# A change to a kernel

A Trainium2 kernel in Tile. Each change is traced through the code before it is run; then its result is given, and at the end why.

## The inputs

From the reference program:

~~~python
D_MODEL = 1024
BATCH = 1
SEQ = 1024
DEPTH = 2
N_EVEN = (DEPTH + 1) // 2
N_ODD = DEPTH // 2
HG_HEADS = 4
HG_DK = 128
HG_DV = 128
HG_WIDTH = HG_HEADS * HG_DK
HG_CHUNK = 32
CV_CH = D_MODEL - HG_HEADS * HG_DV
CV_K = 31
IN_COLS = 4 * HG_WIDTH + 2 * CV_CH
POOL_WINDOWS = (2, 4, 8, 16)
POOL_GROUPS = len(POOL_WINDOWS)
POOL_CH = D_MODEL // POOL_GROUPS
MEM_LEN = 256
XA_HEADS = 4
XA_DH = D_MODEL // XA_HEADS
D_FF = -(-(8 * D_MODEL) // (3 * 256)) * 256
ALPHA = (2 * DEPTH) ** 0.25
BETA = (8 * DEPTH) ** -0.25
LN_EPS = 1e-5
RMS_EPS = 1e-6
kernel_name = "hgrn2_conformer_pool_hybrid_deepnorm"
_drawn_inputs = setup_inputs
def setup_inputs(seed: int = 0) -> dict:
    key = jax.random.key(seed)
    ks = jax.random.split(key, 32)
    f32 = jnp.float32
    nrm = lambda k, shape, scale: jax.random.normal(k, shape, f32) * scale
    gain = lambda k, shape: 1.0 + 0.02 * jax.random.normal(k, shape, f32)
    bias = lambda k, shape: 0.02 * jax.random.normal(k, shape, f32)
    d = D_MODEL
    return {
        "x": jax.random.normal(ks[0], (BATCH, SEQ, d), f32),
        "mem": jax.random.normal(ks[1], (BATCH, MEM_LEN, d), f32),
        "lb_param": nrm(ks[2], (DEPTH + 1, HG_WIDTH), 0.1),
        "mem_ln_g": gain(ks[3], (d,)),
        "mem_ln_b": bias(ks[4], (d,)),
        "ab_w_in": nrm(ks[5], (N_EVEN, d, IN_COLS), d ** -0.5),
        "hg_norm_g": gain(ks[6], (N_EVEN, HG_HEADS * HG_DV)),
        "cv_w": nrm(ks[7], (N_EVEN, CV_K, 1, CV_CH), CV_K ** -0.5),
        "cv_b": bias(ks[8], (N_EVEN, CV_CH)),
        "cv_ln_g": gain(ks[9], (N_EVEN, CV_CH)),
        "cv_ln_b": bias(ks[10], (N_EVEN, CV_CH)),
        "ab_w_out": nrm(ks[11], (N_EVEN, d, d), BETA * d ** -0.5),
        "pool_w": nrm(ks[12], (N_ODD, POOL_GROUPS, POOL_CH, POOL_CH), BETA * POOL_CH ** -0.5),
        "pool_scale": gain(ks[13], (N_ODD, d)),
        "ln_mix_g": gain(ks[14], (DEPTH, d)),
        "ln_mix_b": bias(ks[15], (DEPTH, d)),
        "xa_wq": nrm(ks[16], (DEPTH, d, d), d ** -0.5),
        "xa_wk": nrm(ks[17], (DEPTH, d, d), d ** -0.5),
        "xa_wv": nrm(ks[18], (DEPTH, d, d), d ** -0.5),
        "xa_wo": nrm(ks[19], (DEPTH, d, d), BETA * d ** -0.5),
        "ln_xa_g": gain(ks[20], (DEPTH, d)),
        "ln_xa_b": bias(ks[21], (DEPTH, d)),
        "ffn_wg": nrm(ks[22], (DEPTH, d, D_FF), d ** -0.5),
        "ffn_wu": nrm(ks[23], (DEPTH, d, D_FF), d ** -0.5),
        "ffn_wd": nrm(ks[24], (DEPTH, D_FF, d), BETA * D_FF ** -0.5),
        "ln_ffn_g": gain(ks[25], (DEPTH, d)),
        "ln_ffn_b": bias(ks[26], (DEPTH, d)),
    }
def setup_inputs(seed=0):
    import zlib
    import numpy as np
    out = dict(_drawn_inputs(seed))
    spreads = {}
    factors = {'lb_param': 6.198,
     'mem_ln_g': 8.0,
     'mem_ln_b': 5.569,
     'hg_norm_g': 8.0,
     'cv_b': 8.0,
     'cv_ln_g': 8.0,
     'cv_ln_b': 8.0,
     'pool_scale': 8.0}
    for name, (base, spread) in spreads.items():
        noise = np.random.default_rng([zlib.crc32(name.encode()), seed]).standard_normal(out[name].shape)
        drawn = base * np.exp(spread * noise) if base else spread * noise
        out[name] = __import__('jax').numpy.asarray(drawn.astype(out[name].dtype))
    for name, factor in factors.items():
        out[name] = (out[name] * factor).astype(out[name].dtype)
    return out
~~~

## The kernel

This version passes the check below. Parts that the changes do not touch are left out, as marked.

~~~python
from contextlib import ExitStack
import concourse.bass as bass
import concourse.tile as tile
from concourse import mybir
from concourse._compat import with_exitstack
F32 = mybir.dt.float32
F32R = mybir.dt.float32r
BF16 = mybir.dt.bfloat16
U32 = mybir.dt.uint32
AF = mybir.ActivationFunctionType
ALU = mybir.AluOpType
AX = mybir.AxisListType
P = 128
S = 1024
D = 1024
DC = D // P
NT = S // P
FF = 2816
NFF = FF // P
HF = NFF // 2
MEM = 256
HEADS = 4
CH = 32
CVK = 31
DEPTH = 2
ALPHA = (2 * DEPTH) ** 0.25
LN_EPS = 1e-5
RMS_EPS = 1e-6
SM_SCALE = (D // HEADS) ** -0.5
POOL_WINDOWS = (2, 4, 8, 16)
DOWN = ((1, 0, "B11", 0), (5, 3, "T1", 1), (7, 5, "T3", 3), (6, 4, "T2", None),
        (3, 6, "B22", None), (4, 2, "T4", 2), (2, 1, "B21", None))
C_LB = 0
C_HG = C_LB + 12
C_CVW = C_HG + 4
C_CVB = C_CVW + 4 * CVK
C_CLG = C_CVB + 4
C_CLB = C_CLG + 4
C_END = C_CLB + 4
K_ID = 0
K_CAUSAL = K_ID + P
K_CHUNK = K_CAUSAL + P
K_PREV = K_CHUNK + 4
K_BAND = K_PREV + 4 * 16
K_END = K_BAND + 4 * 2 * P
class Weights:
    def __init__(self, k):
        self.k = k
        self.items = []
        self.pos = self.loaded = self.split = 0
        self.split_ahead = 1
        self.lo_engine = ("vector",)
    def add(self, src, shape, scale=None, raw=False, page=False):
        self.items.append(dict(src=src, shape=shape, scale=scale, keep=raw or page, page=page))
    def load(self):
        k, it = self.k, self.items[self.loaded]
        if it["page"]:
            it["raw"] = k.page(f"wp{self.loaded}", it["shape"])
        else:
            it["raw"] = k.raw.tile([P] + it["shape"], F32, tag="raw", name=f"raw{self.loaded}")
        k.nc.sync.dma_start(it["raw"], it["src"])
        self.loaded += 1
    def split_next(self):
# ... lines 64 to 70 left out
            k.nc.vector.tensor_tensor(r4, r4, it["scale"](), op=ALU.mult)
# ... lines 72 to 77 left out
        self.split += 1
    def ahead(self, n_split, n_dma):
        while self.split < min(len(self.items), self.pos + n_split):
            if self.loaded <= self.split:
                self.load()
            self.split_next()
        while self.loaded < min(len(self.items), self.pos + n_dma):
            self.load()
    def take(self):
        self.ahead(1, 1)
        it = self.items[self.pos]
        self.pos += 1
        self.ahead(self.split_ahead, self.split_ahead + 3)
        return it.pop("raw") if it["keep"] else (it.pop("hi"), it.pop("lo"))
class Kern:
    def __init__(self, ctx, tc, a):
        self.tc, self.nc, self.a = tc, tc.nc, a
        nc = self.nc
        self.pool = ctx.enter_context(tc.tile_pool(name="pages", bufs=a["n_pages"]))
        self.raw = ctx.enter_context(tc.tile_pool(name="rawp", bufs=4))
        dram = ctx.enter_context(tc.tile_pool(name="dram", bufs=1, space=bass.MemoryType.DRAM))
        self.xD = [dram.tile([P, D], F32, name=f"xD{t}") for t in range(NT)]
        self.hD = [dram.tile([7, P, min(2, HF - c), 512], F32, name=f"hD{c}") for c in range(0, HF, 2)]
        self.memT = [dram.tile([P, 4, MEM], F32, name=f"memT{q}") for q in range(2)]
        self.tmp = ctx.enter_context(tc.tile_pool(name="tmp", bufs=4))
        self.small = ctx.enter_context(tc.tile_pool(name="small", bufs=16))
        self.cst = ctx.enter_context(tc.tile_pool(name="cst", bufs=1))
        self.psum = ctx.enter_context(tc.tile_pool(name="psum", bufs=8, space=bass.MemoryType.PSUM))
# ... lines 106 to 112 left out
    def page(self, name, shape, dt=F32):
        self.n += 1
        return self.pool.tile([P] + shape, dt, tag="pg", name=f"{name}_{self.n}")
    def t2(self, name, shape, dt=F32, tag="t2", bufs=4):
        self.n += 1
        return self.tmp.tile([P] + shape, dt, tag=tag, bufs=bufs, name=f"{name}_{self.n}")
    def sm(self, name, n):
        self.n += 1
        return self.small.tile([P, n], F32, tag="sm", name=f"{name}_{self.n}")
    def ps(self, name, shape=(512,)):
        self.n += 1
        return self.psum.tile([P] + list(shape), F32, tag="ps", name=f"{name}_{self.n}")
    @staticmethod
    def _step(q, n):
        while q and n > 0:
            try:
                next(q[0])
                n -= 1
            except StopIteration:
                q.pop(0)
    def pump(self, n=1, n2=1):
        self._step(self.bg3, 1)
        for i, (q, c) in enumerate(((self.bg, n), (self.bg2, n2))):
            self.credit[i] += c
            k = int(self.credit[i])
            self.credit[i] -= k
            self._step(q, k)
    def drain(self):
        while self.bg or self.bg2:
            self.pump()
    def mm3(self, out, lh, ll, rh, rl, start, stop):
        mm = self.nc.tensor.matmul
        mm(out, ll, rh, start=start, stop=False)
        mm(out, lh, rl, start=False, stop=False)
        mm(out, lh, rh, start=False, stop=stop)
    def split(self, hi, lo, src, lo_engine="vector"):
        self.nc.scalar.copy(hi, src)
        getattr(self.nc, lo_engine).tensor_tensor(lo, src, hi.bitcast(F32), op=ALU.subtract)
    def ln_params(self, g, b, n=D):
        nc = self.nc
        gt, bt = self.page("lng", [n]), self.page("lnb", [n])
        nc.sync.dma_start(gt, g.unsqueeze(0).broadcast_to([P, n]))
        nc.sync.dma_start(bt, b.unsqueeze(0).broadcast_to([P, n]))
        return gt, bt
    def rstd(self, out, var, eps):
        nc = self.nc
        nc.gpsimd.tensor_scalar(out, var, 1.0, eps, op0=ALU.mult, op1=ALU.add)
        nc.gpsimd.tensor_tensor(out, out, self.mhalf, op=ALU.pow)
    def ln_stats(self, parts, eps=LN_EPS):
        nc = self.nc
        st = self.sm("st", 6 * len(parts))
        mv = self.sm("mv", 3)
        for i, p in enumerate(parts):
            nc.vector.bn_stats(st[:, 6 * i:6 * i + 6], p)
        nc.vector.bn_aggr(mv[:, 0:2], st.rearrange("p (a b) -> p a b", b=6))
        self.rstd(mv[:, 2:3], mv[:, 1:2], eps)
        return mv
    def add_res(self, x, ps, eh, first=True, acc=None):
        sl = x[:, eh * 512:eh * 512 + 512]
        acc = None if acc is None else acc[:, eh:eh + 1]
        if first or acc is not None:
            self.nc.vector.scalar_tensor_tensor(sl, sl, ALPHA if first else 1.0, ps, op0=ALU.mult, op1=ALU.add, accum_out=acc)
        else:
            self.nc.vector.tensor_tensor(sl, sl, ps, op=ALU.add)
    def ln_a(self, x, st):
        nc = self.nc
        nc.vector.tensor_scalar(st[:, 2:3], st[:, 0:1], st[:, 1:2], -1.0 / D, op0=ALU.add, op1=ALU.mult)
        nc.scalar.activation(self.sq, x, AF.Square, bias=st[:, 2:3], accum_out=st[:, 3:4])
        nc.gpsimd.tensor_scalar(st[:, 3:4], st[:, 3:4], 1.0 / D, LN_EPS, op0=ALU.mult, op1=ALU.add)
        nc.gpsimd.tensor_tensor(st[:, 4:5], st[:, 3:4], self.mhalf, op=ALU.pow)
    def ln_b(self, x, st, gb):
        nc = self.nc
        nc.vector.scalar_tensor_tensor(x, x, st[:, 2:3], gb[0], op0=ALU.add, op1=ALU.mult)
        nc.vector.scalar_tensor_tensor(x, x, st[:, 4:5], gb[1], op0=ALU.mult, op1=ALU.add)
    def transpose(self, out, x):
        self.nc.tensor.transpose(out, x, self.ident)
    def consts(self):
        nc, a = self.nc, self.a
        self.par = self.cst.tile([P, C_END], F32, name="par")
        nc.sync.dma_start(self.par, a["par"])
        self.kc = self.cst.tile([P, K_BAND], F32, name="kc")
# ... lines 194 to 196 left out
        self.prev = self.kc[:, K_PREV:K_PREV + 64].rearrange("p (a b) -> p a b", b=16)
        self.chmask = self.kc[:, K_CHUNK:K_CHUNK + 4]
        self.mhalf_t = self.cst.tile([P, 1], F32, name="mhalf_t")
        nc.gpsimd.memset(self.mhalf_t, -0.5)
        self.mhalf = self.mhalf_t[:, 0:1]
        self.sq = self.cst.tile([P, D], BF16, name="sq")
    def lower_bound(self):
        nc = self.nc
        lbp = self.par[:, C_LB:C_LB + 12]
        lbt = self.cst.tile([P, 32], F32, name="lbt")
# ... lines 207 to 218 left out
    def load_xT(self):
# ... lines 220 to 231 left out
        for h in range(2):
            for raw in raws[h]:
                hi, lo = self.page("xh", [2, 512], F32R), self.page("xl", [2, 512], F32R)
                self.split(hi, lo, raw)
                self.XH[h].append(hi)
                self.XL[h].append(lo)
            if h == 0:
                self.w.split_next()
    def xT_of(self, h, kc):
        return self.XH[h][kc // 2][:, kc % 2, :], self.XL[h][kc // 2][:, kc % 2, :]
    def proj(self, banks, halves=(0, 1), pump=(1.3, 0.6), w=None):
        wh, wl = w or self.w.take()
        for kc in range(DC):
            for h in halves:
                xh, xl = self.xT_of(h, kc)
                self.mm3(banks[h], wh[:, kc, :], wl[:, kc, :], xh, xl, kc == 0, kc == DC - 1)
            self.pump(*pump)
    def conv_taps(self, g, u):
        nc = self.nc
        acc = self.cacc[g] = self.page("cacc", [S])
        w = self.par[:, C_CVW + g * CVK:C_CVW + (g + 1) * CVK]
        nc.vector.tensor_scalar(acc, u, w[:, CVK - 1:CVK], self.par[:, C_CVB + g:C_CVB + g + 1],
                                op0=ALU.mult, op1=ALU.add)
        yield
        for s in range(1, CVK):
            j = CVK - 1 - s
            nc.vector.scalar_tensor_tensor(acc[:, s:], u[:, :S - s], w[:, j:j + 1], acc[:, s:],
                                           op0=ALU.mult, op1=ALU.add)
            yield
    def conv_norm(self):
        nc = self.nc
        live = {}
        uh = ul = None
        for t in range(NT + 2):
            if t < NT:
# ... lines 267 to 269 left out
                mv = self.ln_stats([pt])
                live[t] = self.t2("cvn", [512])
                yield
                nc.vector.tensor_scalar(live[t], pt, mv[:, 0:1], mv[:, 2:3], op0=ALU.subtract, op1=ALU.mult)
            yield
            if t >= 2:
                un = live.pop(t - 2)
                pb = self.ps("cvb", (4, P))
                for g in range(4):
                    self.transpose(pb[:, g, :], un[:, g * P:(g + 1) * P])
                us = self.t2("us", [4, P])
                for g in range(4):
                    nc.scalar.activation(us[:, g, :], pb[:, g, :], AF.Silu, bias=self.par[:, C_CLB + g:C_CLB + g + 1],
                                         scale=self.par[:, C_CLG + g:C_CLG + g + 1])
                if t % 2 == 0:
                    uh, ul = self.page("uh", [2, 4, P], F32R), self.page("ul", [2, 4, P], F32R)
                    self.UT.append((uh, ul))
                self.split(uh[:, t % 2], ul[:, t % 2], us)
            yield
    def hgrn_gates(self, h, f, r):
        nc = self.nc
# ... lines 291 to 294 left out
        ke = self.page("ke", [S])
        dec = self.t2("dec", [S // CH], tag="dec", bufs=2)
        r += [b, kt, ke, dec]
        for i in range(2):
            nc.scalar.activation(b[:, i * 512:i * 512 + 512], f[i], AF.Sigmoid)
            nc.scalar.activation(sn[:, i * 512:i * 512 + 512], f[i], AF.Sigmoid, scale=-1.0)
        yield
        nc.scalar.activation(b, b, AF.Ln, bias=lb, scale=oml)
        yield
        yield
        nc.vector.tensor_tensor_scan(b, self.rmask, b, initial=0.0, op0=ALU.mult, op1=ALU.add)
        yield
        b3 = b.rearrange("p (n c) -> p n c", c=CH)
        nc.scalar.activation(dec, b3[:, :, CH - 1], AF.Exp)
        nc.scalar.activation(kt, b, AF.Exp, scale=-1.0)
        nc.vector.tensor_tensor(ke.rearrange("p (n c) -> p n c", c=CH), b3[:, :, CH - 1:CH].broadcast_to([P, S // CH, CH]), b3,
                                op=ALU.subtract)
        yield
        nc.scalar.activation(b, b, AF.Exp)
        nc.vector.scalar_tensor_tensor(kt, sn, oml, kt, op0=ALU.mult, op1=ALU.mult)
        yield
        nc.scalar.activation(ke, ke, AF.Exp)
        yield
        nc.vector.scalar_tensor_tensor(ke, sn, oml, ke, op0=ALU.mult, op1=ALU.mult)
    def hgrn_core(self, h, qt, kt, ke, dec, vf, sg):
        nc = self.nc
        oT = [None, None]
        sst = [self.szero]
        live = {}
        def stage_a(t):
            tk = slice(t * P, (t + 1) * P)
            pa = self.ps("hga")
            self.transpose(pa[:, 0:P], vf[:, tk])
            self.transpose(pa[:, P:2 * P], ke[:, tk])
            nc.tensor.matmul(pa[:, 2 * P:3 * P], kt[:, tk], qt[:, tk], start=True, stop=True)
            vk = self.t2("vk", [2 * P], tag="vk")
            nc.scalar.copy(vk, pa[:, 0:2 * P])
            vm = self.t2("vm", [4, P])
            for c in range(4):
                nc.scalar.activation(vm[:, c, :], pa[:, 0:P], AF.Copy, scale=self.chmask[:, c:c + 1])
            sc = self.smb[t % 3]
            nc.vector.copy_predicated(sc, self.causal, pa[:, 2 * P:3 * P])
            live[t] = (vk, vm, sc)
        def stage_b(t):
            vk, vm, sc = live[t]
            pd = self.ps("hgd")
            nc.tensor.matmul(pd, vk[:, P:2 * P], vm.rearrange("p a b -> p (a b)"), start=True, stop=True)
            for c in range(4):
                n = 4 * t + c
                if n == S // CH - 1:
                    break
                new = self.ssp.tile([P, P], F32, tag="st", name=f"state{h}_{n}")
                nc.vector.scalar_tensor_tensor(new, sst[n], dec[:, n:n + 1], pd[:, c * P:(c + 1) * P],
                                               op0=ALU.mult, op1=ALU.add)
                sst.append(new)
        def stage_c(t):
            vk, vm, sc = live.pop(t)
            po = self.ps("hgo")
            nc.tensor.matmul(po[:, 0:P], sc, vk[:, 0:P], start=True, stop=False)
            for c in range(4):
                o = t * P + c * CH
                nc.tensor.matmul(po[c * CH:(c + 1) * CH, 0:P], qt[:, o:o + CH], sst[4 * t + c],
                                 start=False, stop=True, tile_position=(0, c * CH))
            ss = self.sm("ss", 2)
            on = self.t2("on", [P], tag="on")
            nc.scalar.activation(on, po[:, 0:P], AF.Square, accum_out=ss[:, 0:1])
            nc.gpsimd.tensor_scalar(ss[:, 1:2], ss[:, 0:1], 1.0 / P, RMS_EPS, op0=ALU.mult, op1=ALU.add)
            nc.gpsimd.tensor_tensor(ss[:, 1:2], ss[:, 1:2], self.mhalf, op=ALU.pow)
            nc.scalar.activation(on, po[:, 0:P], AF.Copy, scale=ss[:, 1:2])
            live[(t, "o")] = on
        def stage_d(t):
            on = live.pop((t, "o"))
            i, j = divmod(t, 4)
            if j == 0:
                oT[i] = self.ps("hgt")
            self.transpose(oT[i][:, j * P:(j + 1) * P], on)
            if j == 3:
                sl = slice(i * 512, i * 512 + 512)
                of = self.t2("of", [512])
                nc.vector.scalar_tensor_tensor(of, oT[i], self.par[:, C_HG + h:C_HG + h + 1], sg[:, sl],
                                               op0=ALU.mult, op1=ALU.mult)
                if i == 0:
                    self.YH[h], self.YL[h] = self.page("oh", [S], F32R), self.page("ol", [S], F32R)
                self.split(self.YH[h][:, sl], self.YL[h][:, sl], of)
        for t in range(NT + 3):
            if t < NT:
                stage_a(t)
                yield
            if 1 <= t < NT + 1:
                stage_b(t - 1)
                yield
            if 2 <= t < NT + 2:
                stage_c(t - 2)
                yield
            if t >= 3:
                stage_d(t - 3)
                yield
    def mixer0(self):
        nc = self.nc
        self.YH, self.YL, self.UT = [None] * 4, [None] * 4, []
        self.cacc = [None] * 4
        self.load_xT()
        self.ssp = self.ctx0.enter_context(self.tc.tile_pool(name="ssp", bufs=10))
        self.smb = []
        for i in range(3):
            self.smb.append(self.ssp.tile([P, P], F32, tag=f"sc{i}", bufs=1, name=f"sc{i}"))
            nc.gpsimd.memset(self.smb[i], 0.0)
        self.szero = self.ssp.tile([P, P], F32, tag="sz", bufs=1, name="szero")
        nc.gpsimd.memset(self.szero, 0.0)
        self.rmask = self.ssp.tile([P, S], BF16, tag="rm", bufs=1, name="rmask")
        nc.gpsimd.memset(self.rmask, 1.0)
        nc.gpsimd.memset(self.rmask.rearrange("p (n c) -> p n c", c=CH)[:, :, 0:1], 0.0)
        for g in range(4):
            bk = [self.ps("gate"), self.ps("gate")]
            ba = [self.ps("a"), self.ps("a")]
            if g == 0:
                w2 = [self.w.take() for _ in range(2)]
                for h in range(2):
                    self.proj(bk, (h,), w=w2[0])
                    self.proj(ba, (h,), w=w2[1])
            else:
                self.proj(bk, pump=(1, 1))
            sig = self.page("sig", [S])
            for i in range(2):
                nc.scalar.activation(sig[:, i * 512:i * 512 + 512], bk[i], AF.Sigmoid)
            if g:
                self.proj(ba, pump=(1, 1))
            for i in range(2):
                sl = slice(i * 512, i * 512 + 512)
                nc.vector.tensor_tensor(sig[:, sl], ba[i], sig[:, sl], op=ALU.mult)
            self.bg2.append(self.conv_taps(g, sig))
            if g == 1:
                self.lower_bound()
                self.bg.append(self.mem_prep())
        self.w.lo_engine = ("vector",)
        for h in range(4):
            f = [self.ps("f"), self.ps("f")]
            self.proj(f)
            r = []
            self.bg3.append(self.hgrn_gates(h, f, r))
            q = [self.ps("q"), self.ps("q")]
            self.proj(q)
            self._step(self.bg3, 100)
            eb, kt, ke, dec = r
            for i in range(2):
                sl = slice(i * 512, i * 512 + 512)
                nc.vector.tensor_tensor(eb[:, sl], q[i], eb[:, sl], op=ALU.mult)
            v = [self.ps("v"), self.ps("v")]
            self.proj(v)
            vf = self.page("vf", [S])
            for i in range(2):
                nc.scalar.copy(vf[:, i * 512:i * 512 + 512], v[i])
            gg = [self.ps("g"), self.ps("g")]
            self.proj(gg)
            sg = self.page("sg", [S])
            for i in range(2):
                nc.scalar.activation(sg[:, i * 512:i * 512 + 512], gg[i], AF.Silu)
            self.bg.append(self.hgrn_core(h, eb, kt, ke, dec, vf, sg))
    def mixer0_out(self):
        gb = self.ln_params(self.a["ln_mix_g"][0], self.a["ln_mix_b"][0])
        self.x = []
        def load():
            t = len(self.x)
            if t < NT:
                self.x.append(self.page("x", [D]))
                self.nc.sync.dma_start(self.x[t], self.a["x"][t * P:(t + 1) * P, :])
        load()
        load()
        st = []
        self.w.split_ahead = 2
        for eh in range(2):
            wo = [self.w.take() for _ in range(4)]
            for t in range(NT):
                while len(self.UT) < t // 2 + 1 or (self.bg and t == 0):
                    self.pump()
                tk = slice(t * P, (t + 1) * P)
                load()
                po = self.ps("po")
                for kc in range(8):
                    wh, wl = wo[kc // 2]
                    yh, yl = (self.YH[kc][:, tk], self.YL[kc][:, tk]) if kc < 4 else [
                        u[:, t % 2, kc - 4, :] for u in self.UT[t // 2]]
                    self.mm3(po, yh, yl, wh[:, kc % 2, :], wl[:, kc % 2, :],
                             kc == 0, kc == 7)
                    self.pump(1, 1)
                if eh == 0:
                    st.append(self.sm("lst", 5))
                self.add_res(self.x[t], po, eh, acc=st[t])
                if eh == 1:
                    self.ln_a(self.x[t], st[t])
                    if t:
                        self.ln_b(self.x[t - 1], st[t - 1], gb)
                    if t == 4:
                        self.w.ahead(3, 5)
        self.w.ahead(4, 6)
        self.ln_b(self.x[-1], st[-1], gb)
    def mem_prep(self):
        nc = self.nc
        gb = self.ln_params(self.a["mem_ln_g"], self.a["mem_ln_b"])
        mt = [self.page("mem", [D]) for _ in range(2)]
        for i in range(2):
            nc.sync.dma_start(mt[i], self.a["mem"][i * P:(i + 1) * P, :])
        yield
        mv = []
        for i in range(2):
            mv.append(self.ln_stats([mt[i][:, 0:512], mt[i][:, 512:1024]]))
            yield
        for i in range(2):
            nc.vector.scalar_tensor_tensor(mt[i], mt[i], mv[i][:, 0:1], gb[0], op0=ALU.subtract, op1=ALU.mult)
            yield
            nc.vector.scalar_tensor_tensor(mt[i], mt[i], mv[i][:, 2:3], gb[1], op0=ALU.mult, op1=ALU.add)
            yield
        for _ in range(4):
            yield
        for q in range(2):
            mf = self.page("mf", [4, MEM])
            for r in range(2):
                pt = self.ps("mt", (2, MEM))
                for j in range(2):
                    dc = q * 4 + r * 2 + j
                    for i in range(2):
                        self.transpose(pt[:, j, i * P:(i + 1) * P], mt[i][:, dc * P:(dc + 1) * P])
                nc.scalar.copy(mf[:, 2 * r:2 * r + 2, :], pt)
                yield
            nc.sync.dma_start(self.memT[q], mf)
    def mem_load(self):
        self.M = [self.w.take() for _ in range(2)]
    def mem_proj(self, H, L):
        for jc in range(8):
            if jc % 4 == 0:
                H.append(self.page("kh", [4, MEM], F32R))
                L.append(self.page("kl", [4, MEM], F32R))
            wh, wl = self.w.take()
            pk = self.ps("pk", (MEM,))
            for kc in range(DC):
                mh, ml = self.M[kc // 4]
                self.mm3(pk, wh[:, kc, :], wl[:, kc, :], mh[:, kc % 4, :], ml[:, kc % 4, :], kc == 0, kc == DC - 1)
                if kc == DC - 1:
                    self.split(H[-1][:, jc % 4, :], L[-1][:, jc % 4, :], pk)
                yield
    def mem_k(self):
        self.KH, self.KL = [], []
        self.mem_load()
        yield from self.mem_proj(self.KH, self.KL)
    def mem_v(self, load):
        self.VH, self.VL = [], []
        if load:
            self.mem_load()
        yield from self.mem_proj(self.VH, self.VL)
        self.M = None
    def build_A(self):
        KH, KL = self.KH, self.KL
        self.w.split_ahead = 2
        self.w.lo_engine = ("vector", "gpsimd")
        self.AH, self.AL = [], []
        for dc in range(DC):
            wh, wl = self.w.take()
            hi, lo = self.page("ah", [D], F32R), self.page("al", [D], F32R)
            for hp in range(2):
                pa = self.ps("pa")
                for hh in range(2):
                    for j in range(2):
                        jc = (hp * 2 + hh) * 2 + j
                        self.mm3(pa[:, hh * MEM:(hh + 1) * MEM], wh[:, jc, :], wl[:, jc, :],
                                 KH[jc // 4][:, jc % 4, :], KL[jc // 4][:, jc % 4, :], j == 0, j == 1)
                sl = slice(hp * 512, hp * 512 + 512)
                self.split(hi[:, sl], lo[:, sl], pa)
            self.AH.append(hi)
            self.AL.append(lo)
    def tok_T(self, x):
        hi, lo = self.page("th", [8, P], F32R), self.page("tl", [8, P], F32R)
        for q in range(2):
            pt = self.ps("pt", (4, P))
            for j in range(4):
                c = 4 * q + j
                self.transpose(pt[:, j, :], x[:, c * P:(c + 1) * P])
            self.split(hi[:, 4 * q:4 * q + 4, :], lo[:, 4 * q:4 * q + 4, :], pt)
        return hi, lo
    def softmax(self, ps2):
        nc = self.nc
        p = self.page("p", [HEADS, MEM])
        mx, nb, sm, rs = self.sm("mx", 4), self.sm("nb", 4), self.sm("sums", 4), self.sm("rs", 4)
        for i in range(2):
            nc.vector.tensor_reduce(mx[:, 2 * i:2 * i + 2], ps2[i].rearrange("p (a b) -> p a b", b=MEM), axis=AX.X, op=ALU.max)
        nc.vector.tensor_scalar(nb, mx, -SM_SCALE, 0.0, op0=ALU.mult, op1=ALU.add)
        for h in range(HEADS):
            nc.scalar.activation(p[:, h, :], ps2[h // 2][:, (h % 2) * MEM:(h % 2 + 1) * MEM], AF.Exp,
                                 bias=nb[:, h:h + 1], scale=SM_SCALE, accum_out=sm[:, h:h + 1])
        nc.vector.reciprocal(rs, sm)
        for h in range(HEADS):
            nc.vector.tensor_scalar(p[:, h, :], p[:, h, :], rs[:, h:h + 1], None, op0=ALU.mult)
        return p
    def attn_scores(self):
        self.Pm = []
        nxt = self.tok_T(self.x[0])
        for t in range(NT):
            th, tl = nxt
            if t + 1 < NT:
                nxt = self.tok_T(self.x[t + 1])
            sc = [self.ps("s"), self.ps("s")]
            for n in range(2):
                sl = slice(n * 512, n * 512 + 512)
                for dc in range(DC):
                    self.mm3(sc[n], th[:, dc, :], tl[:, dc, :], self.AH[dc][:, sl], self.AL[dc][:, sl], dc == 0, dc == DC - 1)
            self.Pm.append(self.softmax(sc))
        del self.AH, self.AL
    def build_VWo(self):
        VH, VL = self.VH, self.VL
        self.w.split_ahead = 3
        self.VWH, self.VWL = [], []
        for h in range(HEADS):
            if h == 3:
                self.w.split_ahead = 1
            wo = [self.w.take() for _ in range(2)]
            for mc in range(2):
                hi, lo = self.page("vh", [D], F32R), self.page("vl", [D], F32R)
                for n in range(2):
                    sl = slice(n * 512, n * 512 + 512)
                    pv = self.ps("pv")
                    for j in range(2):
                        jc = 2 * h + j
                        m = slice(mc * P, (mc + 1) * P)
                        self.mm3(pv, VH[jc // 4][:, jc % 4, m], VL[jc // 4][:, jc % 4, m], wo[j][0][:, sl], wo[j][1][:, sl],
                                 j == 0, j == 1)
                    self.split(hi[:, sl], lo[:, sl], pv)
                self.VWH.append(hi)
                self.VWL.append(lo)
    def attn_out(self, layer):
        nc = self.nc
        gb = self.ln_params(self.a["ln_xa_g"][layer], self.a["ln_xa_b"][layer])
        nxt = self.tok_T(self.Pm[0].rearrange("p a b -> p (a b)"))
        for t in range(NT):
# ... lines 627 to 630 left out
            for n in range(2):
                sl = slice(n * 512, n * 512 + 512)
                po = self.ps("ao")
                for c in range(8):
                    self.mm3(po, ph[:, c, :], pl[:, c, :], self.VWH[c][:, sl], self.VWL[c][:, sl], c == 0, c == 7)
                self.add_res(self.x[t], po, n, acc=st)
            self.ln_a(self.x[t], st)
            if t:
# ... lines 639 to 644 left out
            if t == 6:
                self.w.ahead(1, 4)
        self.w.ahead(2, 4)
        self.ln_b(self.x[-1], prev, gb)
        for t in range(NT - 2, NT):
            nc.scalar.dma_start(self.xD[t], self.x[t])
        del self.VWH, self.VWL, self.Pm
    def half_T(self, h):
        f = [self.page("xf", [2, 512]) for _ in range(4)]
        for dc in range(DC):
            pt = self.ps("xt")
            for t in range(4):
                self.transpose(pt[:, t * P:(t + 1) * P], self.x[4 * h + t][:, dc * P:(dc + 1) * P])
            if dc % 2:
                self.nc.vector.tensor_copy(f[dc // 2][:, 1, :], pt)
            else:
                self.nc.scalar.copy(f[dc // 2][:, 0, :], pt)
        return f
    def block(self, pages):
        r = []
        for p in pages:
            hi, lo = self.page("xh", [2, 512], F32R), self.page("xl", [2, 512], F32R)
            self.split(hi, lo, p)
            r += [(hi[:, j, :], lo[:, j, :]) for j in range(2)]
        return r
    def ffn_first_half(self):
        self.XF = self.half_T(0)
        self.XB = {1: self.block(self.XF[:2]), 2: self.block(self.XF[2:])}
    def ffn(self, layer):
        nc = self.nc
        tt = nc.vector.tensor_tensor
        X = self.XB
        f0, self.XF = self.XF, None
        def operand(src, lo_engine="vector"):
            pg = self.page("op", [2, 4, P], F32R)
            nc.scalar.copy(pg[:, 0], src)
            getattr(nc, lo_engine).tensor_tensor(pg[:, 1], src, pg[:, 0].bitcast(F32), op=ALU.subtract)
            return [(pg[:, 0, k, :], pg[:, 1, k, :]) for k in range(4)]
        def operands(order, lo_engine="vector"):
# ... lines 684 to 709 left out
        def product(bank, w, x):
            for k in range(4):
                self.mm3(bank, w[k][0], w[k][1], x[k][0], x[k][1], k == 0, k == 3)
# ... lines 713 to 723 left out
            def put(lo, src):
                return lambda: nc.scalar.dma_start(dst[lo:lo + src.shape[1]].rearrange("s p n -> p s n"), src)
# ... lines 726 to 745 left out
        def state(m):
            if m % 2 == 0:
                pair["g"] = [self.page("sg", [2, 512]) for _ in range(2)]
                return dict(g=pair["g"])
            return dict(g=pair["g"], h=[self.page("hf", [2, 512]) for _ in range(2)], n=0)
        self.w.split_ahead = 1
        self.w.lo_engine = ("vector",)
        w4 = [self.w.take() for _ in range(2)]
        st = [state(0)]
        st.append(state(1))
        def plain(i, m, j, mid=None):
            b = self.ps("pl")
            w = w4[2 * i + m]
            for kc in range(DC):
                x = (X[1] if kc < 4 else X[2]) if j == 0 else (X[0] if kc < 4 else X[3])
                self.mm3(b, w[0][:, kc, :], w[1][:, kc, :], x[kc % 4][0], x[kc % 4][1], kc == 0, kc == DC - 1)
                if kc == 4 and mid is not None:
                    mid()
            self.emit_later()
            finish(m, st[m], i, j, None, b)
# ... lines 766 to 787 left out
        X[4] = self.block(f0[2:])
        self.w.split_ahead = 0
        plain(1, 1, 1)
        X.pop(0)
        f0 = f1 = w4 = None
        order = (1, 6, 2, 7, 5, 4, 3)
        stream = [(m, j) for m in range(2, NFF) for j in order]
        def all_ops():
            for m in range(2, NFF):
                yield from operands(order)
        src = all_ops()
        made = []
        self.down_ops = self.down_operands()
        self.down_made = []
        for n, (m, j) in enumerate(stream):
# ... lines 803 to 805 left out
            if j == 1:
                st = state(m)
            w = made.pop(0)
            b = self.ps(f"P{j}")
            product(b, w, X[j])
# ... lines 811 to 815 left out
            if j == 1:
                p1 = self.t2("p1", [512])
                nc.scalar.copy(p1, b)
            elif j == 6:
                u2 = self.t2("u2", [512])
                tt(u2, b, p1, op=ALU.add)
            elif j == 2:
                finish(m, st, 0, 0, p1, b)
            elif j == 7:
                u3 = self.t2("u3", [512])
                tt(u3, b, u2, op=ALU.add)
            elif j == 5:
                finish(m, st, 1, 1, u3, b)
                tt(u2, b, u2, op=ALU.add)
            elif j == 4:
                finish(m, st, 1, 0, u3, b)
            else:
                finish(m, st, 0, 1, u2, b)
        self.XB = X = w = None
        pair.clear()
        st = None
        self.ffn_down(layer)
    def emit_later(self):
        run = [f for n, f in self.later if n <= 0]
        self.later[:] = [(n - 1, f) for n, f in self.later if n > 0]
        for f in run:
            f()
    def down_operands(self):
# ... lines 844 to 846 left out
        for j, _, _, _ in DOWN:
            for g in range(len(self.hD)):
# ... lines 849 to 855 left out
                elif j == 7:
                    B22[g] = self.w.take()
                    b = B12.pop(g)
                    tt(b, B22[g], b, op=ALU.subtract)
                elif j == 6:
                    b = B11[g]
                    tt(b, B22[g], b, op=ALU.subtract)
                elif j == 3:
                    b = B22.pop(g)
                elif j == 4:
                    B21[g] = self.w.take()
                    b = B11.pop(g)
                    tt(b, B21[g], b, op=ALU.subtract)
                else:
                    b = B21.pop(g)
                r = []
                for src, eng in ((a, "gpsimd"), (b, "vector")):
                    hi, lo = self.page("dh", list(a.shape[1:]), F32R), self.page("dl", list(a.shape[1:]), F32R)
                    self.split(hi, lo, src, eng)
                    r += [hi, lo]
                a = b = src = hi = lo = None
                yield r
                r = None
    def ffn_down(self, layer):
        nc = self.nc
        NG = len(self.hD)
        self.w.split_ahead = 0
        made, src = self.down_made, self.down_ops
        self.x, sts = [], []
        left = len(DOWN) * NG
        def more(n):
            while len(made) < min(n, left):
                made.append(next(src))
        def mm(bank, o, p, g, i):
            tk = slice(p * P, (p + 1) * P)
            c = 2 * g + i
            self.mm3(bank, o[0][:, i, tk], o[1][:, i, tk], o[2][:, i, :], o[3][:, i, :], c == 0, c == HF - 1)
        def norm_a(t):
            self.ln_a(self.x[t], sts[t])
        def norm_b(t):
            self.ln_b(self.x[t], sts[t], gb)
            if layer == DEPTH - 1:
                nc.sync.dma_start(self.a["out"][t * P:(t + 1) * P, :], self.x[t])
        U = None
        for n, (j, _, _, _) in enumerate(DOWN):
            last = j == 2
            banks = [self.ps(f"D{j}") for _ in range(4)]
            split = 3 if last else NG
            hold = []
            for g in range(NG):
                more(3)
                o = made.pop(0)
                left -= 1
                self.emit_later()
                if n == 0 and g < 4:
                    for _ in range(2):
                        t = len(self.x) // 2 + 4 * (len(self.x) % 2)
                        self.x.append(self.page("x", [D]))
                        nc.sync.dma_start(self.x[-1], self.xD[t])
                if g >= split:
                    hold.append((g, o))
                    continue
                for i in range(o[0].shape[1]):
                    for p in range(4):
                        mm(banks[p], o, p, g, i)
                if last and g < 2:
                    for t in (4 + 2 * g, 5 + 2 * g):
                        norm_b(t)
            if n == 0:
                self.x = self.x[0::2] + self.x[1::2]
                sts = [self.sm("lst", 5) for _ in range(NT)]
                U = [self.page("U", [2, 512]) for _ in range(2)]
            if j == 4:
                gb = self.ln_params(self.a["ln_ffn_g"][layer], self.a["ln_ffn_b"][layer])
            for p in range(4):
                b, x0, x1, s0, s1 = banks[p], self.x[p], self.x[p + 4], sts[p], sts[p + 4]
                u = U[p // 2][:, p % 2, :] if U else None
                if j == 1:
                    nc.scalar.copy(u, b)
                    self.add_res(x0, b, 0)
                elif j == 5:
                    self.add_res(x0, b, 1)
                    self.add_res(x1, b, 1)
                elif j == 7:
                    self.add_res(x1, b, 0)
                    self.add_res(x1, b, 1, first=False)
                elif j == 6:
                    nc.vector.tensor_tensor(u, b, u, op=ALU.add)
                    for x, eh in ((x0, 1), (x1, 0)):
                        sl = x[:, eh * 512:eh * 512 + 512]
                        nc.gpsimd.tensor_tensor(sl, sl, u, op=ALU.add)
                    self.add_res(x1, u, 1, first=False, acc=s1)
                elif j == 3:
                    self.add_res(x0, b, 1, first=False, acc=s0)
                elif j == 4:
                    self.add_res(x1, b, 0, first=False, acc=s1)
                    norm_a(p + 4)
                else:
                    for g, o in hold:
                        for i in range(o[0].shape[1]):
                            mm(b, o, p, g, i)
                    self.add_res(x0, b, 0, first=False, acc=s0)
                    norm_a(p)
                    if p:
                        norm_b(p - 1)
            if j == 6:
                U = u = None
            banks = b = None
        hold = o = None
        self.down_ops = self.down_made = None
        self.last = (self.x[3], sts[3], gb)
        if layer == DEPTH - 1:
            norm_b(3)
    def mixer1(self):
        nc = self.nc
        pscale = self.pscale = self.page("pscale", [D])
        nc.sync.dma_start(pscale, self.a["pool_scale"].broadcast_to([P, D]))
        self.band = []
        for i in range(2):
            self.band.append(self.page("band", [4, P]))
            nc.sync.dma_start(self.band[i], self.a["consts"][:, K_BAND + i * 512:K_BAND + (i + 1) * 512].rearrange(
                "p (a b) -> p a b", b=P))
        self.w.split_ahead = 2
        for n, _ in enumerate(self.mem_k()):
            if n == 8:
                self.ln_b(*self.last)
        filler = self.mem_v(False)
        gb = self.ln_params(self.a["ln_mix_g"][1], self.a["ln_mix_b"][1])
        pw = [self.w.take() for _ in range(2)]
        def window(t):
            ph, pl = self.page("ph", [8, P], F32R), self.page("pl", [8, P], F32R)
            for q in range(2):
                pt = self.ps("pp", (4, P))
                for j in range(4):
                    c = 4 * q + j
                    g = c // 2
                    cs = slice(c * P, (c + 1) * P)
                    nc.tensor.matmul(pt[:, j, :], self.x[t][:, cs], self.band[0 if t == 0 else 1][:, g, :], start=True, stop=t == 0)
                    if t > 0:
                        nc.tensor.matmul(pt[:, j, 0:16], self.xlast[:, cs], self.prev[:, g, :], start=False, stop=True)
                self.split(ph[:, 4 * q:4 * q + 4, :], pl[:, 4 * q:4 * q + 4, :], pt)
            return ph, pl
        nxt = window(0)
        for t in range(NT):
# ... lines 1000 to 1004 left out
            for n in range(2):
                po = self.ps("py")
                for gg in range(2):
                    g = 2 * n + gg
                    for cc in range(2):
                        self.mm3(po[:, gg * 256:(gg + 1) * 256], ph[:, 2 * g + cc, :], pl[:, 2 * g + cc, :],
                                 pw[n][0][:, 2 * gg + cc, :], pw[n][1][:, 2 * gg + cc, :], cc == 0, cc == 1)
                self.add_res(self.x[t], po, n, acc=st)
            self.ln_a(self.x[t], st)
            if t:
# ... lines 1015 to 1019 left out
    def plan(self):
        a, w = self.a, self.w
        def mem_k(l):
            for q in range(2):
                w.add(self.memT[q], [4, MEM])
            for i in range(8):
                w.add(a["wk"][l, i], [8, P])
        def mem_v(l):
            for i in range(8):
                w.add(a["wv"][l, i], [8, P])
        def attn(l):
            for i in range(8):
                w.add(a["wqT"][l, i], [8, P])
            for i in range(8):
                w.add(a["xa_wo"][l, i * P:(i + 1) * P, :], [D])
        def ffn(l):
            for c in range(2):
                w.add(a["wg"][l, HF * c], [8, P])
                w.add(a["wu"][l, HF * c], [8, P])
            for m in range(2, NFF):
                for r in range(2):
                    w.add(a["wg" if m % 2 == 0 else "wu"][l, m // 2 + HF * r], [8, P], raw=True)
            for _, sl, _, b in DOWN:
                for g, h in enumerate(self.hD):
                    w.add(h[sl], [min(2, HF - 2 * g), 512], raw=True)
                    if b is not None:
                        w.add(a["wd"][l, b // 2, b % 2, :, 2 * g:min(2 * g + 2, HF), :], [min(2, HF - 2 * g), 512], page=True)
        for i in range(24):
            w.add(a["w_in"][i], [8, P])
# ... lines 1049 to 1064 left out
    def build(self):
# ... lines 1066 to 1068 left out
        with ExitStack() as c0:
# ... lines 1070 to 1075 left out
            self.mixer0_out()
        for _ in self.mem_v(True):
            pass
        self.dump(1, self.x)
        self.YH = self.YL = self.UT = None
        for l in range(DEPTH):
            if l:
                self.mixer1()
# ... lines 1084 to 1088 left out
            self.attn_out(l)
            self.dump(3 if l == 0 else 6, self.x)
            self.ffn(l)
            self.dump(4, self.x)
    def dump(self, i, tiles, lo=None):
        if "dbg" in self.a:
            for j, t in enumerate(tiles):
                s = t.rearrange("p a b -> p (a b)") if len(t.shape) == 3 else t
                if lo is not None:
                    q = self.page("dbg", [D])
                    self.nc.vector.tensor_tensor(q, t.bitcast(F32), lo[j].bitcast(F32), op=ALU.add)
                    s = q
                self.nc.sync.dma_start(self.a["dbg"][i, j], s)
@with_exitstack
def trunk_kernel(ctx: ExitStack, tc: tile.TileContext, **a):
    a.setdefault("n_pages", 44)
    ctx.enter_context(tc.manual_schedule())
    Kern(ctx, tc, a).build()
# ... lines 1107 to 1109 left out
    def cols(w):
        l, d, n = w.shape
        return w.reshape(l, d // P, P, n // P, P).transpose(0, 3, 2, 1, 4)
    def ch(v, r):
        return v.reshape(r, 4, P).transpose(2, 0, 1).reshape(P, r * 4)
# ... lines 1115 to 1125 left out
    same = (i[:, None] // CH == i[None, :] // CH) & (i[:, None] <= i[None, :])
# ... lines 1127 to 1149 left out
def kernel(**inputs):
    import concourse.bacc as bacc
    from concourse.bass_utils import run_bass_kernel_spmd
    nc = bacc.Bacc("TRN2", target_bir_lowering=False, num_devices=1, dynamic_dma_scratch_size=1024)
    arrays = layout(inputs)
    aps = {k: nc.dram_tensor(f"in_{k}", v.shape, mybir.dt.from_np(v.dtype), kind="ExternalInput").ap() for k, v in arrays.items()}
    aps["out"] = nc.dram_tensor("out_x", (S, D), F32, kind="ExternalOutput").ap()
    with tile.TileContext(nc) as tc:
        trunk_kernel(tc, **aps)
    r = run_bass_kernel_spmd(nc, [{f"in_{k}": v for k, v in arrays.items()}], core_ids=[0])
    return r.results[0]["out_x"].reshape(1, S, D)
~~~

## The check

Each version is built for the chip and then run in the instruction-level simulator with its race detector on. The run must end, and the outputs must be finite and agree with the reference within bounds. A version can fail by a data race, a semaphore race, a deadlock, NaN or inf, wrong values, a read of memory that it has not written, or a refusal by the build. The simulator fills memory that was never written with NaN and refuses most reads of bytes that still belong to an earlier tile. Tile gives a tile its slot at its first write; tiles of one tag take their slots in the order in which the code first writes them, while other ready work may be reordered; a deadlock over slots is found when the kernel is built. The race detector takes semaphore waits and drains, with what follows from them, as order. Queue order serves between TensorE's matmuls and transposes, except in the row-tile case below; on another engine it does not order a compute instruction's write after an earlier compute instruction's read, whatever the distance. It also counts as data races, when nothing orders them, two engines on one PSUM bank and 32-partition quadrant, reads included; two matmuls from different row tiles of one tiling mode into one bank and quadrant; and two Pool instructions in which different Q7 cores both read or both write the same 16 partitions, the cores being counted from each operand's start partition. A wait on an engine's compute instruction covers its earlier compute instructions. Most reads of SBUF or PSUM bytes last written under another tensor's name are refused, padding included.

## Change 1, to the kernel above

~~~diff
--- before.py
+++ after.py
@@ -329,16 +329,16 @@
             nc.tensor.matmul(pa[:, 2 * P:3 * P], kt[:, tk], qt[:, tk], start=True, stop=True)
             vk = self.t2("vk", [2 * P], tag="vk")
             nc.scalar.copy(vk, pa[:, 0:2 * P])
-            vm = self.t2("vm", [4, P])
-            for c in range(4):
-                nc.scalar.activation(vm[:, c, :], pa[:, 0:P], AF.Copy, scale=self.chmask[:, c:c + 1])
             sc = self.smb[t % 3]
             nc.vector.copy_predicated(sc, self.causal, pa[:, 2 * P:3 * P])
-            live[t] = (vk, vm, sc)
+            live[t] = (vk, sc)
         def stage_b(t):
-            vk, vm, sc = live[t]
+            vk, sc = live[t]
             pd = self.ps("hgd")
-            nc.tensor.matmul(pd, vk[:, P:2 * P], vm.rearrange("p a b -> p (a b)"), start=True, stop=True)
+            for c in range(4):
+                rows = slice(c * CH, (c + 1) * CH)
+                nc.tensor.matmul(pd[:, c * P:(c + 1) * P], vk[rows, P:2 * P], vk[rows, 0:P], start=True, stop=True,
+                                 tile_position=(c * CH, 0))
             for c in range(4):
                 n = 4 * t + c
                 if n == S // CH - 1:
@@ -348,7 +348,7 @@
                                                op0=ALU.mult, op1=ALU.add)
                 sst.append(new)
         def stage_c(t):
-            vk, vm, sc = live.pop(t)
+            vk, sc = live.pop(t)
             po = self.ps("hgo")
             nc.tensor.matmul(po[:, 0:P], sc, vk[:, 0:P], start=True, stop=False)
             for c in range(4):
~~~

### Trace

1. The diff, hunk by hunk.
- Hunk 1, `stage_a`: removes tile `vm` (tag "t2", [128,4,128] fp32) and four ScalarE `activation` reads of `pa[:, 0:P]` scaled by `chmask`; `live[t]` becomes `(vk, sc)`.
- Hunk 1, `stage_b`: one matmul into `pd` (tag "ps") becomes four, writing `pd[:, c*P:(c+1)*P]` from `vk[rows, P:2*P]` and `vk[rows, 0:P]`, each `start=True, stop=True`, `tile_position=(c*CH, 0)`.
- Hunk 2, `stage_c`: unpacks `(vk, sc)`.

2. Removed block. `vm` had one reader, the old `pd` matmul; `stage_c` unpacked it without use. Among the waits that go: ScalarE on a free "t2" slot, TensorE on `vm`, and VectorE `copy_predicated` on the four activations (same bank). The remaining neighbours on `pa` are `nc.scalar.copy(vk, pa[:, 0:2 * P])` and `copy_predicated`: two engines on one tile, which Tile serializes per bank. One fewer "t2" tile per trip lowers slot demand, and "ps" still gets one `pd` per `stage_b`.

3. Who writes the new operands? `nc.scalar.copy(vk, pa[:, 0:2 * P])` writes all 128 partitions by 256 columns under the name `vk` in `stage_a(t)`. Columns 0:128 hold transposed `vf[:, tk]`, columns 128:256 transposed `ke[:, tk]`; partition is token. `stage_b(t)` is traced one loop trip later. `vk(t)` is last read in `stage_c(t)`, as before, so "vk" with `bufs=4` sees no longer lifetime.

4. Values. Old: `pd[k, c*128+v]` = sum over 128 tokens of ke·v·chmask[token, c]. `layout` builds `chmask` and is left out, so its contents are not printed. New: the sum runs over tokens 32c to 32c+31. The consumer uses `n = 4 * t + c` and `dec[:, n:n + 1]` with `CH = 32`, so chunk n of tile t is tokens 32c..32c+31. The new sum is the state increment that recurrence needs.

5. Legality. lhsT is [32,128] and rhs [32,128], both fp32 SBUF, starting at partition 32c; the output is [128,128] fp32 PSUM from partition 0. The Trainium skill, "TensorE: Matmul & The Clock Gate", states that the tile's row must match the operands' start partition and its column the output's, at 0/32/64/96. Here rows are 0, 32, 64, 96 and column 0: both match. Each output is 128 columns, within one bank.

6. Addresses, by hand. `self.ps("hgd")` has the default shape (512,): 512 × 4 B = 2048 B, exactly one bank.
- t=0, c=0: row tile 0, bytes 0–511, partitions 0–127.
- c=1: row tile 32, bytes 512–1023.
- c=2: row tile 64, bytes 1024–1535.
- c=3: row tile 96, bytes 1536–2047.
Trips t=4 and t=7 repeat this on their own `pd`. At t=7 the `break` at n=31 sits in the second loop, so all four matmuls still issue.

7. Do four `start=True` flags spoil one another? The Trainium skill, "PSUM — Partial Sum Buffer", states that `first_mm` clears the written-bits of the bank, not the data. Each matmul is a complete group on its own columns and nothing accumulates afterwards. Run one at a time, the four blocks stay intact.

8. Is anything ordering the four writes? All land in one bank, all four quadrants (M=128), from four different row tiles of one 32×128 tiling mode. The readers `scalar_tensor_tensor(new, sst[n], ..., pd[:, c * P:(c + 1) * P])` are traced in the second loop, after all four matmuls, so no VectorE access falls between c=0 and c=1 to force a semaphore. The operands share one producer, the `vk` copy, which c=0 already waits on. Tile gives two TensorE instructions in one tile queue order only. The PSUM page above says that different row tiles cannot use one bank at once and that software must synchronize them; it reports an error at four or more fp32 columns per matmul. The check excludes row tiles from queue order and counts such a pair as a race. So c=0 and c=1 of `stage_b(0)`, head 0, are an unordered pair on every schedule.

9. Does `stage_c` contradict this? Its `tile_position=(0, c * CH)` matmuls use row 0 throughout, with column tiles writing partitions `c*CH:(c+1)*CH`, a separate quadrant each. That is a different case and is unchanged.

10. Weighing. Steps 2 to 7 close. The build conditions of step 5 are met by the printed lines, so a refusal is only a possibility. The row-tile conflict of step 8 is certain and is met at the first `stage_b`, before any output is compared. The forecast is a data race on the bank of `pd`.

Verdict before the run: it fails with a data race (chance of passing: 4 in 100).

### Result

The version failed with a data race.

~~~text
PsumBankConflict: PSUM bank conflict (core 0): PE WRITE(hgd_111_1069) and the earlier PE WRITE(hgd_111_1069) both use PSUM bank 0, partitions 0-31, and nothing orders them: the earlier instruction is PE instruction #617 and engine PE is only synchronized with PE instructions through #601. PSUM collision: two Tensor Engine matmuls from different row tiles (stationary operands at SBUF partitions 0 and 32, tiling mode 32x128) write the same PSUM bank quadrant (partitions 0-127 and 0-127) without ordering. The PE array runs different row tiles of one tiling mode concurrently; on trn2 this is NRT error 1004 (PSUM_COLLISION) at 4 or more fp32 columns per matmul and silently wrong sums at 1-2 columns.
Prior Instruction I-1070 :  PE Matmult wait:S[Activation_49]>=49 out=[dt.float32@hgd_111_1069_set:[[512, 128], [1, 128]]] in=[dt.float32@vk_108_1046_set:[[256, 32], [1, 128]], dt.float32@vk_108_1046_set+128:[[256, 32], [1, 128]]] start_tensor_calc=True stop_tensor_calc=True tile_size=(32, 128) tile_position=(0, 0) 
Current Instruction I-1071 :  PE Matmult out=[dt.float32@hgd_111_1069_set+128:[[512, 128], [1, 128]]] in=[dt.float32@vk_108_1046_set+8192:[[256, 32], [1, 128]], dt.float32@vk_108_1046_set+8320:[[256, 32], [1, 128]]] start_tensor_calc=True stop_tensor_calc=True tile_size=(32, 128) tile_position=(32, 0) 
  Fi
~~~

## Trying a fix

Step 8 already found this. PE instruction #617 (I-1070, row tile 0) is the c=0 write of `hgd_111_1069`; I-1071 (row tile 32) is c=1. PE is synchronized only through #601. Cross-engine waits between them would repair it; interleaving the readers supplies those without more banks.

~~~diff
--- before.py
+++ after.py
@@ -337,11 +337,10 @@
             pd = self.ps("hgd")
             for c in range(4):
+                n = 4 * t + c
+                if n == S // CH - 1:
+                    break
                 rows = slice(c * CH, (c + 1) * CH)
                 nc.tensor.matmul(pd[:, c * P:(c + 1) * P], vk[rows, P:2 * P], vk[rows, 0:P], start=True, stop=True,
                                  tile_position=(c * CH, 0))
-            for c in range(4):
-                n = 4 * t + c
-                if n == S // CH - 1:
-                    break
                 new = self.ssp.tile([P, P], F32, tag="st", name=f"state{h}_{n}")
                 nc.vector.scalar_tensor_tensor(new, sst[n], dec[:, n:n + 1], pd[:, c * P:(c + 1) * P],
~~~

Each VectorE read of `pd` waits for its matmul, and the next matmul waits for that read because Tile serializes two engines on one bank. Adjacent row tiles are thus ordered. The `break` at n=31 drops only an unread block. The count stays at one bank per trip, and at most nine states are live against `bufs=10`. The remaining risk is that Tile tracks disjoint columns more finely than the bank, or wrong values from the left-out mask layout; both look small. Chance of passing: 88 in 100.

The patched version passed the check.

The run confirms that the interleaving orders the row tiles and that, with the unread last block skipped, the outputs stay within bounds; the patched version was not run on a chip. It cures the fault and keeps `vm` removed. It gives up any overlap of the four matmuls: each later one now also waits for a `scalar_tensor_tensor` state update. Mending at `self.ps("hgd")`, with one bank per chunk, would avoid that wait but take more banks; it was not tried.

## Why change 1 failed

The Trainium skill, "PSUM — Partial Sum Buffer", decides it: different row tiles must not use one bank at once, and software must order them; disjoint columns do not help. Before the change a single TensorE write per `pd` left no such pair.

A chip would be harmed too (not run): each matmul writes 128 fp32 columns, above the 4 at which that page reports error 1004.

The trace in hindsight. Step 8 decided it, on the addresses of step 6. The results settle the doubt of step 10: the build accepted the row-tiled fp32 matmuls of step 5, row 96 included. Step 4 rested partly on the left-out `layout` for `chmask`. The first run stopped at the race, before any output was compared; the patched version's outputs, which depend on the values of steps 4 and 7, agreed with the reference within bounds.

To carry over. When a change splits a matmul into row tiles (`tile_position` with different rows), work out each output's PSUM bank and quadrants. Column slices of one 512-column fp32 tile share a bank, and TensorE queue order does not order writes from different row tiles of one tiling mode into one bank and quadrant. A read by another engine between two such writes can supply the order.
